# MoE weight streaming: a one-use tenth landing buffer overlaid on dead attention storage, new unit-to-slot bookkeeping, and a last weight unit loaded in two halves

A Trainium2 kernel in raw Bass, reviewed for correctness before it was run.

## The reference

~~~python
import jax, jax.numpy as jnp
from jax import lax
import numpy as np
D_MODEL = 1024
BATCH = 1
SEQ = 256
DEPTH = 2
N_A_LAYERS = DEPTH // 2
N_B_LAYERS = DEPTH - N_A_LAYERS
N_DENSE = (DEPTH + 1) // 2
N_MOE = DEPTH // 2
D_RNN = D_MODEL
RNN_BLOCKS = 8
RNN_BLOCK_W = D_RNN // RNN_BLOCKS
CONV_W = 4
LRU_C = 8.0
HEAD_DIM = 64
N_Q_HEADS = D_MODEL // HEAD_DIM
N_KV_HEADS = 4
GROUP = N_Q_HEADS // N_KV_HEADS
WINDOW = 128
BLOCK = 128
ROPE_THETA = 10000.0
D_FF = 3 * D_MODEL
N_EXPERTS = 8
TOP_K = 2
D_FF_EXPERT = 7 * D_MODEL // 2
EPS = 1e-6
F32 = jnp.float32
kernel_name = "hybrid_rglru_yoco_swa_sink_moe"
def rms_norm(x, g):
    x32 = x.astype(F32)
    y = x32 * lax.rsqrt(jnp.mean(x32 * x32, axis=-1, keepdims=True) + EPS)
    return (y * g.astype(F32)).astype(x.dtype)
def modulate(x, g, shift, scale):
    return rms_norm(x, g) * (1 + scale[:, None, :]) + shift[:, None, :]
def rope_tables(positions, dtype):
    inv = ROPE_THETA ** (-jnp.arange(0, HEAD_DIM, 2, dtype=F32) / HEAD_DIM)
    ang = positions.astype(F32)[..., None] * inv
    return jnp.cos(ang)[:, :, None, :].astype(dtype), jnp.sin(ang)[:, :, None, :].astype(dtype)
def rotary(x, cos, sin):
    x1, x2 = jnp.split(x, 2, axis=-1)
    return jnp.concatenate([x1 * cos - x2 * sin, x2 * cos + x1 * sin], axis=-1)
def rglru_mixer(h, w_in, conv_w, conv_b, gx_w, gx_b, ga_w, ga_b, lam, w_out):
    bsz, seq, _ = h.shape
    xb, yb = jnp.split(h @ w_in, 2, axis=-1)
    xp = jnp.pad(xb, ((0, 0), (CONV_W - 1, 0), (0, 0)))
    xc = conv_b + xp[:, 0:seq] * conv_w[0]
    for k in range(1, CONV_W):
        xc = xc + xp[:, k:k + seq] * conv_w[k]
    xblk = xc.reshape(bsz, seq, RNN_BLOCKS, RNN_BLOCK_W)
    r_gate = jax.nn.sigmoid((jnp.einsum('bsnc,ncd->bsnd', xblk, ga_w).reshape(bsz, seq, D_RNN) + ga_b).astype(F32))
    i_gate = jax.nn.sigmoid((jnp.einsum('bsnc,ncd->bsnd', xblk, gx_w).reshape(bsz, seq, D_RNN) + gx_b).astype(F32))
    log_a = -LRU_C * r_gate * jax.nn.softplus(-lam.astype(F32))
    a = jnp.exp(log_a)
    b = jnp.sqrt(-jnp.expm1(2.0 * log_a)) * (i_gate * xc.astype(F32))
    def combine(left, right):
        a1, b1 = left
        a2, b2 = right
        return a1 * a2, a2 * b1 + b2
    _, hs = lax.associative_scan(combine, (a, b), axis=1)
    return (hs.astype(h.dtype) * jax.nn.gelu(yb)) @ w_out
def band_mask(nblk):
    n = jnp.arange(nblk)[:, None, None]
    i = jnp.arange(BLOCK)[None, :, None]
    j = jnp.arange(2 * BLOCK)[None, None, :]
    s = n * BLOCK - BLOCK + j
    d = n * BLOCK + i - s
    return (d >= 0) & (d < WINDOW) & (s >= 0)
def shared_kv(x, c_act, kv_norm, kv_ada_w, kv_ada_b, w_kv, k_norm, cos, sin):
    bsz, seq, _ = x.shape
    shift, scale = jnp.split(c_act @ kv_ada_w + kv_ada_b, 2, axis=-1)
    h = modulate(x, kv_norm, shift, scale)
    k, v = jnp.split(h @ w_kv, 2, axis=-1)
    k = k.reshape(bsz, seq, N_KV_HEADS, HEAD_DIM)
    v = v.reshape(bsz, seq, N_KV_HEADS, HEAD_DIM)
    k = rotary(rms_norm(k, k_norm), cos, sin)
    nblk = seq // BLOCK
    def to_windows(t):
        tb = t.reshape(bsz, nblk, BLOCK, N_KV_HEADS, HEAD_DIM).transpose(1, 0, 2, 3, 4)
        prev = jnp.concatenate([jnp.zeros_like(tb[:1]), tb[:-1]], axis=0)
        return jnp.concatenate([prev, tb], axis=2)
    return to_windows(k), to_windows(v)
def swa_sink_attention(h, w_q, q_norm, sinks, w_o, k_win, v_win, mask, cos, sin):
    bsz, seq, _ = h.shape
    nblk = seq // BLOCK
    q = (h @ w_q).reshape(bsz, seq, N_Q_HEADS, HEAD_DIM)
    q = rotary(rms_norm(q, q_norm), cos, sin)
    qb = q.reshape(bsz, nblk, BLOCK, N_KV_HEADS, GROUP, HEAD_DIM).transpose(1, 0, 2, 3, 4, 5)
    sink = sinks.astype(F32).reshape(N_KV_HEADS, GROUP)
    scale = HEAD_DIM ** -0.5
    def block_attn(args):
        qi, ki, vi, mi = args
        s = jnp.einsum('bqkgd,bskd->bkgqs', qi, ki).astype(F32) * scale
        s = jnp.where(mi[None, None, None], s, -jnp.inf)
        sink_col = jnp.broadcast_to(sink[None, :, :, None, None], s.shape[:-1] + (1,))
        p = jax.nn.softmax(jnp.concatenate([s, sink_col], axis=-1), axis=-1)[..., :-1]
        return jnp.einsum('bkgqs,bskd->bqkgd', p.astype(vi.dtype), vi)
    o = lax.map(block_attn, (qb, k_win, v_win, mask))
    o = o.transpose(1, 0, 2, 3, 4, 5).reshape(bsz, seq, N_Q_HEADS * HEAD_DIM)
    return o @ w_o
def swiglu(h, w_gu, w_down):
    g, u = jnp.split(h @ w_gu, 2, axis=-1)
    return (jax.nn.silu(g) * u) @ w_down
def moe_swiglu(h, w_router, w_gu, w_down):
    bsz, seq, d = h.shape
    t = h.reshape(-1, d)
    logits = (t @ w_router).astype(F32)
    top_v, top_i = lax.top_k(logits, TOP_K)
    top_w = jax.nn.softmax(top_v, axis=-1)
    gates = jnp.sum(jax.nn.one_hot(top_i, N_EXPERTS, dtype=F32) * top_w[..., None], axis=1)
    out = jnp.zeros_like(t)
    for e in range(N_EXPERTS):
        out = out + gates[:, e:e + 1].astype(t.dtype) * swiglu(t, w_gu[e], w_down[e])
    return out.reshape(bsz, seq, d)
def setup_inputs(seed: int = 0) -> dict:
    key = jax.random.key(seed)
    ks = iter(jax.random.split(key, 40))
    nrm = lambda shape, s: jax.random.normal(next(ks), shape, F32) * s
    gain = lambda shape: 1.0 + 0.05 * jax.random.normal(next(ks), shape, F32)
    D = D_MODEL
    x = nrm((BATCH, SEQ, D), 1.0)
    c = nrm((BATCH, D), 1.0)
    offs = jax.random.randint(next(ks), (BATCH, 1), 0, 1024, dtype=jnp.int32)
    positions = (offs + jnp.arange(SEQ, dtype=jnp.int32)[None, :]).astype(jnp.int32)
    ada_w = nrm((DEPTH, D, 6 * D), 0.1 * D ** -0.5)
    ada_b = nrm((DEPTH, 6 * D), 0.02)
    mix_norm = gain((DEPTH, D))
    ffn_norm = gain((DEPTH, D))
    a_w_in = nrm((N_A_LAYERS, D, 2 * D_RNN), D ** -0.5)
    a_conv_w = nrm((N_A_LAYERS, CONV_W, D_RNN), CONV_W ** -0.5)
    a_conv_b = nrm((N_A_LAYERS, D_RNN), 0.02)
    a_gx_w = nrm((N_A_LAYERS, RNN_BLOCKS, RNN_BLOCK_W, RNN_BLOCK_W), RNN_BLOCK_W ** -0.5)
    a_gx_b = nrm((N_A_LAYERS, D_RNN), 0.02)
    a_ga_w = nrm((N_A_LAYERS, RNN_BLOCKS, RNN_BLOCK_W, RNN_BLOCK_W), RNN_BLOCK_W ** -0.5)
    a_ga_b = nrm((N_A_LAYERS, D_RNN), 0.02)
    u = jax.random.uniform(next(ks), (N_A_LAYERS, D_RNN), F32, 0.9, 0.999)
    sig = u ** (1.0 / LRU_C)
    a_lambda = jnp.log(sig) - jnp.log1p(-sig)
    a_w_out = nrm((N_A_LAYERS, D_RNN, D), D_RNN ** -0.5)
    kv_norm = gain((D,))
    kv_ada_w = nrm((D, 2 * D), 0.1 * D ** -0.5)
    kv_ada_b = nrm((2 * D,), 0.02)
    w_kv = nrm((D, 2 * N_KV_HEADS * HEAD_DIM), D ** -0.5)
    k_norm = gain((HEAD_DIM,))
    b_w_q = nrm((N_B_LAYERS, D, N_Q_HEADS * HEAD_DIM), D ** -0.5)
    b_q_norm = gain((N_B_LAYERS, HEAD_DIM))
    b_sinks = nrm((N_B_LAYERS, N_Q_HEADS), 1.0)
    b_w_o = nrm((N_B_LAYERS, N_Q_HEADS * HEAD_DIM, D), (N_Q_HEADS * HEAD_DIM) ** -0.5)
    f_w_gu = nrm((N_DENSE, D, 2 * D_FF), D ** -0.5)
    f_w_down = nrm((N_DENSE, D_FF, D), D_FF ** -0.5)
    m_router = nrm((N_MOE, D, N_EXPERTS), D ** -0.5)
    m_w_gu = nrm((N_MOE, N_EXPERTS, D, 2 * D_FF_EXPERT), D ** -0.5)
    m_w_down = nrm((N_MOE, N_EXPERTS, D_FF_EXPERT, D), D_FF_EXPERT ** -0.5)
    return {"x": x, "c": c, "positions": positions, "ada_w": ada_w, "ada_b": ada_b,
            "mix_norm": mix_norm, "ffn_norm": ffn_norm, "a_w_in": a_w_in, "a_conv_w": a_conv_w,
            "a_conv_b": a_conv_b, "a_gx_w": a_gx_w, "a_gx_b": a_gx_b, "a_ga_w": a_ga_w,
            "a_ga_b": a_ga_b, "a_lambda": a_lambda, "a_w_out": a_w_out, "kv_norm": kv_norm,
            "kv_ada_w": kv_ada_w, "kv_ada_b": kv_ada_b, "w_kv": w_kv, "k_norm": k_norm,
            "b_w_q": b_w_q, "b_q_norm": b_q_norm, "b_sinks": b_sinks, "b_w_o": b_w_o,
            "f_w_gu": f_w_gu, "f_w_down": f_w_down, "m_router": m_router, "m_w_gu": m_w_gu,
            "m_w_down": m_w_down}
def reference(x, c, positions, ada_w, ada_b, mix_norm, ffn_norm, a_w_in, a_conv_w, a_conv_b,
              a_gx_w, a_gx_b, a_ga_w, a_ga_b, a_lambda, a_w_out, kv_norm, kv_ada_w, kv_ada_b,
              w_kv, k_norm, b_w_q, b_q_norm, b_sinks, b_w_o, f_w_gu, f_w_down, m_router,
              m_w_gu, m_w_down):
    cos, sin = rope_tables(positions, x.dtype)
    c_act = jax.nn.silu(c)
    mask = band_mask(x.shape[1] // BLOCK)
    k_win = None
    v_win = None
    for l in range(DEPTH):
        mod = c_act @ ada_w[l] + ada_b[l]
        sh1, sc1, g1, sh2, sc2, g2 = jnp.split(mod, 6, axis=-1)
        if l < N_A_LAYERS:
            h = modulate(x, mix_norm[l], sh1, sc1)
            y = rglru_mixer(h, a_w_in[l], a_conv_w[l], a_conv_b[l], a_gx_w[l], a_gx_b[l],
                            a_ga_w[l], a_ga_b[l], a_lambda[l], a_w_out[l])
        else:
            if l == N_A_LAYERS:
                k_win, v_win = shared_kv(x, c_act, kv_norm, kv_ada_w, kv_ada_b, w_kv, k_norm, cos, sin)
            bi = l - N_A_LAYERS
            h = modulate(x, mix_norm[l], sh1, sc1)
            y = swa_sink_attention(h, b_w_q[bi], b_q_norm[bi], b_sinks[bi], b_w_o[bi],
                                   k_win, v_win, mask, cos, sin)
        x = x + (1 + g1[:, None, :]) * y
        h = modulate(x, ffn_norm[l], sh2, sc2)
        if l % 2 == 0:
            y = swiglu(h, f_w_gu[l // 2], f_w_down[l // 2])
        else:
            y = moe_swiglu(h, m_router[l // 2], m_w_gu[l // 2], m_w_down[l // 2])
        x = x + (1 + g2[:, None, :]) * y
    return x
_drawn_inputs = setup_inputs
def setup_inputs(seed=0):
    import zlib
    import numpy as np
    out = dict(_drawn_inputs(seed))
    spreads = {}
    factors = {'a_gx_b': 4.029, 'a_ga_b': 19.016, 'b_sinks': 21.918, 'k_norm': 3.33, 'b_q_norm': 8.0}
    for name, (base, spread) in spreads.items():
        noise = np.random.default_rng([zlib.crc32(name.encode()), seed]).standard_normal(out[name].shape)
        drawn = base * np.exp(spread * noise) if base else spread * noise
        out[name] = __import__('jax').numpy.asarray(drawn.astype(out[name].dtype))
    for name, factor in factors.items():
        out[name] = (out[name] * factor).astype(out[name].dtype)
    return out
~~~

## The kernel before

This version passed the check below.

Parts that the change does not touch are left out, as marked.

~~~python
import math
from contextlib import ExitStack
import concourse.bass as bass
from concourse import mybir
F32 = mybir.dt.float32
I32 = mybir.dt.int32
F32R = mybir.dt.float32r
BF16 = mybir.dt.bfloat16
ALU = mybir.AluOpType
ACT = mybir.ActivationFunctionType
AX = mybir.AxisListType
P = 128
D = 1024
SEQ = 256
KC = D // P
NB = SEQ // P
D_FF = 3 * D
FE = 7 * D // 2
E = 8
HD = 64
NH = D // HD
NKV = 4
EPS = 1e-6
LRU_C = 8.0
CAP = 96
NBLK = -(-SEQ // CAP)
RING = 7
WB = 4
SLOT = 4096
UC = 512
PAIRS_DENSE = D_FF // (2 * P)
TB = 32
TBLKS = CAP // TB
SW = FE // 2
SUPERS = FE // SW
ROWS = SW // P
SEG = SW // 4
PER_SET = 8
UNITS = 3 * SUPERS * PER_SET
BIG = 2 * SW
SLOTS = 9
JOB_SLOTS = 16
FIRST = 0
SORTED = E - 1
SLOT_RANK = (0, 3, 4, 1, 5, 6, 2)
FEW = 3
CAP_FEW = 64
BLOCKS = [TBLKS] + [2 if r < FEW else TBLKS for r in SLOT_RANK]
ROW_TURN, ROW_ADD = 3, 6
ADD_STEP = 4
NEG = -1e30
TWO_PI = (6.28125, 0.0019350051879882812, 3.019916050561733e-07)
# ... lines 53 to 58 left out
def build(nc, x, c, positions, inv_freq, ada_w, ada_b, mix_norm, ffn_norm, a_w_in, a_conv_w, a_conv_b,
# ... lines 60 to 62 left out
    with ctx:
        def sb(name, shape, dt=F32):
            return ctx.enter_context(nc.sbuf_tensor(name, shape, dt))
        def sem(name):
            return ctx.enter_context(nc.semaphore(name))
# ... lines 68 to 70 left out
        A = sb("A", [P, KC, SEQ])
# ... lines 72 to 85 left out
        mask = sb("mask", [P, 3 * P])
        iota = sb("iota", [P, NBLK * CAP])
        rms = sb("rms", [P, SEQ])
        rstd = sb("rstd", [P, SEQ])
# ... lines 90 to 99 left out
        qg = sb("qg", [P, HD])
        sinks = sb("sinks", [P, NH])
        half_pi = sb("half_pi", [P, 1])
        ssq = sb("ssq", [P, 2, 8])
        mx = sb("mx", [P, NH, 2])
        nm = sb("nm", [P, NH, 2])
        sm = sb("sm", [P, NH, 2])
        es = sb("es", [P, NH, 2])
        rt_w = sb("rt_w", [P, KC, E])
        rt = sb("rt", [P, 12, NB, E + 1])
# ... lines 110 to 116 left out
        psum = ctx.enter_context(nc.psum_tensor("psum", [P, 8, 512], F32))
        bank = [psum[:, i, :] for i in range(8)]
        with ExitStack() as region:
            def shared(name, shape, dt=F32):
                return region.enter_context(nc.sbuf_tensor(name, shape, dt))
            H = shared("H", [P, KC, SEQ])
            G = shared("G", [P, KC, SEQ])
            B = shared("B", [P, KC, SEQ])
            C = shared("C", [P, KC, SEQ])
            Dd = shared("Dd", [P, KC, SEQ])
            dup = shared("dup", [P, 1024])
            spare = shared("spare", [P, 1024])
            rtmp = shared("rtmp", [P, UC])
            kT = shared("kT", [P, NKV, SEQ])
            vt = shared("vt", [P, NB, NKV * HD])
            sqb = shared("sqb", [P, 2, UC])
            qw = shared("qw", [P, 2, UC])
        with ExitStack() as region:
            dhi = shared("dhi", [P, WB, 1024], F32R)
            fh = shared("fh", [P, KC, SEQ], F32R)
            fl = shared("fl", [P, KC, SEQ], F32R)
            dlo = shared("dlo", [P, WB, 1024], F32R)
            gh = shared("gh", [P, 2, 2, SEQ], F32R)
            gl = shared("gl", [P, 2, 2, SEQ], F32R)
        with ExitStack() as region:
            xe = shared("xe", [P, 2, KC, CAP])
            sg = shared("sg", [P, SUPERS, 3, SEG])
            hT = shared("hT", [P, 2, ROWS, CAP])
            y_low = shared("y_low", [P, D], F32R)
            acc = shared("acc", [P, NB, D])
            selT_r = shared("selT_r", [P, SEQ], F32R)
            with ExitStack() as in_turn:
                late_acc = in_turn.enter_context(nc.sbuf_tensor("late_acc", [P, 2, UC], F32))
            with ExitStack() as in_turn:
                y_high = in_turn.enter_context(nc.sbuf_tensor("y_high", [P, D], F32R))
            orow = shared("orow", [P, D])
            ring_more = shared("ring_more", [P, 2 * SW])
            pick = shared("pick", [P, NB, E, CAP])
        ada_acc = lambda v: (sqb if v % 4 < 2 else qw)[:, v % 2, :]
        cpad = dup[:, 0:32 * KC].rearrange("p (k m) -> p k m", k=KC)
        cpad_late = spare[:, 768:1024].rearrange("p (k m) -> p k m", k=KC)
        iota_i = rtmp[:, 0:NBLK * CAP].bitcast(I32)
        cosq = spare[:, 0:NB * HD].rearrange("p (b d) -> p b d", b=NB)
        sinq = spare[:, NB * HD:2 * NB * HD].rearrange("p (b d) -> p b d", b=NB)
        kdup = dup[:, :].rearrange("p (b h t d) -> p b h t d", b=NB, h=NKV, t=2)
        pa_rows, pb_rows = B[:, 0, 0:P], B[:, 0, P:2 * P]
        flat = lambda t: t[:, :, :].rearrange("p k n -> p (k n)")
        Pb = [part.rearrange("p (b n) -> p b n", b=2) for part in (
            flat(Dd)[:, 0:6 * P], flat(Dd)[:, 6 * P:12 * P], flat(C)[:, 0:6 * P])]
        PT = flat(G)[:, 0:12 * P].rearrange("p (b n) -> p b n", b=4)
        htok = A[:, :, :].rearrange("p k n -> p (k n)").rearrange("p (b n) -> p b n", b=NB)
        xin = Dd[:, :, :].rearrange("p k n -> p (k n)").rearrange("p (b n) -> p b n", b=NB)
        rt_aff = H[:, 0, 0:KC * E].rearrange("p (k e) -> p k e", k=KC)
        rt_shift = H[:, 0, KC * E:KC * E + E]
        squared = flat(B)[:, 0:UC]
        row_sq = sm[:, 0:NB, :]
        row_ms, row_rms, row_rstd = mx[:, 0, :], mx[:, 1, :], mx[:, 2, :]
        g2row = xT[:, 0:4, :].rearrange("p k n -> p (k n)")
        y = xT[:, 4:8, :].rearrange("p k n -> p (k n)")
        sel = mask[:, 0:NB * CAP].rearrange("p (b n) -> p b n", b=NB)
        selg = rms[:, 0:NB * CAP].rearrange("p (b n) -> p b n", b=NB)
        selT = rstd[0:CAP, :]
        back = silu[:, :, :].rearrange("p b n -> p (b n)")
        square = lambda i: rt[:, 0:7, :, :].rearrange("p a b e -> p (a b e)")[
            :, i * SORTED * SORTED:(i + 1) * SORTED * SORTED].rearrange("p (s e) -> p s e", s=SORTED)
        less, chosen = square(0), square(1)
        slot_rank, place, order_i = tg[:, 0, 1:E], rank[:, 1, 0, 1:E], tok_i[:, 0, 1:E]
        gates, pos, msk = rt[:, 9, :, 0:E], rt[:, 10, :, 0:E], rt[:, 11, :, 0:E]
        CA_BIAS, CA_MIX = 0, 112
        CB = P
        CB_FFN, CB_KVN, CB_CONVW, CB_CONVB, CB_GXB, CB_GAB, CB_LAM, CB_C = (
            CB, CB + 16, CB + 24, CB + 56, CB + 64, CB + 72, CB + 80, CB + 88)
        NB_ROWS = 96
# ... lines 190 to 192 left out
        ring_full = [sem(f"ring_full{i}") for i in range(RING)]
        unit_full = [sem(f"unit_full{i}") for i in range(JOB_SLOTS)]
        consts = sem("consts")
        par_tp = sem("par_tp")
# ... lines 197 to 312 left out
        orow_out = sem("orow_out")
        def moe_part(gu, down, kind, c):
            if kind == "d":
                t, h = c // 4, c % 4
# ... lines 317 to 319 left out
            return gu[c * P:(c + 1) * P, c0:c0 + FE]
        def job_raw(slot):
            return ring_all[:, SW * slot:SW * slot + SW]
        def job_pair(gu, down, kind, t, c, i):
            at = SW * (i % JOB_SLOTS)
            dst = ring_all[:, at:at + 2 * SW]
# ... lines 326 to 350 left out
        ACC_FULL_AT = {T: T // 2 + 1 for T in range(10)}
        ADA_IN_DENSE = 15
        ADA_ROWS = 4
        TURNED = range(10, 26)
# ... lines 355 to 372 left out
        job_sets = list(job_order())
        def used_up_to(kind, e, units=PER_SET):
            return 2 * (PER_SET * moe_sets.index((kind, e)) + units)
        def step_order(pairs):
# ... lines 377 to 382 left out
        DSTEPS = len(dense_steps)
# ... lines 384 to 386 left out
        def ada_summed_by(t):
            return [v for n, (p, _) in enumerate(dense_steps) for v, k in ada_ops_beside(n)
                    if k == KC - 1 and dense_pair_time(n) == t]
        def ada_events():
            sum_at, turn_at = {}, {}
# ... lines 392 to 402 left out
        ADA_LATE = [v for v in range(10, 10 + ADA_IN_DENSE) if ada_turn_at_step.get(v, DSTEPS) >= DSTEPS]
        def ada_unit(v):
            w, v0 = (ada_w[0], 0) if v < 12 else (kv_ada_w, 12) if v < 16 else (ada_w[1], 16)
            unit(("ada", v), cols_of(w, (v - v0) * UC), ada_used(v))
        def in_unit(i):
            unit(("in", i), cols_of(a_w_in[0], i * UC), (xb_full if i < 2 else yb_full, 2 * (i % 2) + 2))
        def out_unit(i):
            unit(("out", i), cols_of(a_w_out[0], i * UC), (out_full, 2 * i + 2))
        for v in range(4):
            ada_unit(v)
# ... lines 413 to 434 left out
        unit("kv", cols_of(w_kv, 0), task_end(1))
        ada_unit(25)
        for i in range(2):
            unit(("q", i), cols_of(b_w_q[0], i * UC), task_end(3 + 2 * i))
        for v in (27, 26):
            unit(("ada", v), cols_of(ada_w[1], (v - 16) * UC), (late_mm, 28 - v))
        for i in range(2):
            unit(("o", i), cols_of(b_w_o[0], i * UC), (o_full, 2 * i + 2))
        U0 = len(units)
        full_at, sofar = [], [0] * RING
        for u in range(U0):
            s = (u - U0) % RING
            sofar[s] += 16 * len(units[u])
            full_at.append((s, sofar[s]))
        assert PER_SET * len(job_sets) == UNITS and UNITS % JOB_SLOTS == 0 and 2 * len(moe_sets) == E * len(job_sets)
        def unit_at(n):
            return 16 * (n // SLOTS + 1)
        three = [b == TBLKS for b in BLOCKS]
        y_moves = [sum(TBLKS if m else 1 for m in three[:e]) for e in range(E + 1)]
        per_job = 16 * UNITS // JOB_SLOTS
        def job_full(slot, i):
            loaded = -(-(E * UNITS // 2 - slot) // SLOTS) if slot < SLOTS else 0
            return 16 * loaded - E * per_job + 16 * (i // JOB_SLOTS + 1)
        moe_place = [*range(5), 8, *range(5, 8)]
        def slot_free(n):
            if n >= SLOTS:
                return [(unit_used, 2 * (n - SLOTS + 1))]
            at = moe_place[n]
            if at == 8:
                return [(pv_mm, NH // 2)]
            first, last = BIG * at // SLOT, (BIG * at + BIG - 1) // SLOT
            return [last_use[U0 - RING + s] for s in range(first, last + 1)]
        acc_tasks = 6
        ACC_FREE_AT = {T: T // 2 + 1 for T in range(6)}
        def after(eng, sem, v):
            if not isinstance(v, int) or v > 0:
                eng.wait_ge(sem, v)
        def wait_free(eng, T):
            eng.wait_ge(acc_free[T % 2], ACC_FREE_AT[T])
        def more_jobs(eng, job, **how):
            reg = eng.alloc_register(f"job_{eng.engine.name}")
            eng.reg_mov(reg, E)
            most = eng.value_load(cnt_i[0:1, E:E + 1], min_val=0, max_val=SEQ)
            with eng.If(most > CAP):
                with eng.Fori(0, E) as e:
                    n = eng.value_load(cnt_i[0:1, bass.ds(e, 1)], min_val=0, max_val=SEQ)
                    with eng.If(n > CAP):
                        for b in range(1, NBLK):
                            j = eng.snap(reg, min_val=E, max_val=E * NBLK)
                            job(j, e, b, **how)
                            eng.reg_add(reg, reg, 1)
        def dense_raw(t, part):
            row = part if part < 4 else 2 * (t % 2) + part - 4
            s = full_at[name_of[("gu", t) if part < 4 else ("down", t // 2)]][0]
            return ring[s][:, 1024 * row:1024 * (row + 1)]
        def moe_raw(slot):
            at = moe_place[slot]
            return ring_all[:, BIG * at:BIG * at + BIG] if at < 8 else ring_more[:, :]
        late_bank = lambda v: bank[0 if v == 26 else 7]
        gate_banks, up_banks = psum[:, 0:3, :], psum[:, 3:6, :]
        half_banks = lambda t: psum[:, 3 * t:3 * t + 3, :]
        y_banks = psum[:, 6:8, :].rearrange("p b n -> p (b n)")
        y_sums = lambda e: y_banks if e < E - 1 else psum[:, 0:2, :].rearrange("p b n -> p (b n)")
        listed = rank[:, 2, :, :]
        pieces = [(n, i) for i in range(2) for n in range(NB)]
        picked = lambda e, k: psum[:, 6 + k // 4, (k % 4) * CAP:(k % 4) * CAP + TB * BLOCKS[e]]
        side_bank = lambda T: bank[(0, 1, 6, 7)[T]]
        gate_bank = lambda k: bank[(4, 5)[k % 2]]
        out_half = lambda a: bank[(4, 5, 0, 1)[a // 2]][:, SEQ * (a % 2):SEQ * (a % 2) + SEQ]
        stat_bank = lambda q: bank[6 if q == 1 else 4]
        ada_bank = lambda v: bank[2 + v % 2]
        row_bank = lambda v: bank[6 + v % 2]
# ... lines 507 to 512 left out
        CONSTS = 15 + SORTED
# ... lines 514 to 519 left out
        ROWS_ON_SP = 5
        block = ctx.enter_context(nc.Block())
        @block.sync
        def _(sp):
            sp.dma_start(xin[:, 0:NB, :], x[0].rearrange("(b p) n -> p b n", p=P)).then_inc(x_in, 16)
            for dst, r, src in rows[:ROWS_ON_SP]:
                v = src.rearrange("(r n) -> r n", n=P)
                sp.dma_start(dst[r:r + v.shape[0], :], v).then_inc(par_in, 16)
            for u, parts in enumerate(units):
                s = full_at[u][0]
                if u >= RING:
                    sp.wait_ge(*last_use[u - RING])
                for dst, src in parts:
                    sp.dma_start(dst(ring[s]), src).then_inc(ring_full[s], 16)
                if u == RING - 1:
                    with nc.allow_non_contiguous_dma(reason="256 positions, one per partition"):
                        sp.dma_start(pos_i[:, :], positions[0].rearrange("(b p) -> p b", p=P)).then_inc(misc_in, 16)
                    sp.dma_start(inv_bc[:, :], inv_freq.to_broadcast([P, HD // 2])).then_inc(misc_in, 16)
                    sp.dma_start(kg[:, :], k_norm[None, :].to_broadcast([P, HD])).then_inc(misc_in, 16)
                    sp.dma_start(qg[:, :], b_q_norm.to_broadcast([P, HD])).then_inc(misc_in, 16)
                    sp.dma_start(sinks[:, :], b_sinks.to_broadcast([P, NH])).then_inc(misc_in, 16)
                    sp.dma_start(rt_w[:, :, :], m_router[0].rearrange("(k p) e -> p k e", p=P)).then_inc(misc_in, 16)
            taken = {FIRST: (m_w_gu[0][FIRST], m_w_down[0][FIRST])}
            def weights_of(e):
                if e not in taken:
                    if e == 1:
                        sp.wait_ge(order_ready, 1)
                    at = sp.value_load(order_i[0:1, e - 1:e], min_val=0, max_val=E - 1)
                    taken[e] = (m_w_gu[0][bass.ds(at, 1)].rearrange("o r n -> (o r) n"),
                                m_w_down[0][bass.ds(at, 1)].rearrange("o r n -> (o r) n"))
                return taken[e]
            for s, (kind, e) in enumerate(moe_sets):
                for c in range(PER_SET):
                    n = PER_SET * s + c
                    for free in slot_free(n):
                        sp.wait_ge(*free)
                    sp.dma_start(moe_raw(n % SLOTS), moe_part(*weights_of(e), kind, c)).then_inc(unit_full[n % SLOTS], 16)
            for p, (n, i) in enumerate(pieces):
                cols_of_i = slice(512 * i, 512 * i + 512)
                sp.wait_ge(added, len(pieces) * (E - 1) + p + 1)
                sp.dma_start(out[0][n * P:(n + 1) * P, cols_of_i], acc[:, n, cols_of_i]).then_inc(out_set, 16)
            def job(j, e, blk=0):
                sp.wait_ge(out_set, 16 * len(pieces))
                gu = m_w_gu[0][bass.ds(e, 1)].rearrange("o r n -> (o r) n")
                down = m_w_down[0][bass.ds(e, 1)].rearrange("o r n -> (o r) n")
                for s, (kind, t) in enumerate(job_sets):
                    for c in range(0, PER_SET, 2):
                        i = PER_SET * s + c
                        sp.wait_ge(unit_used, j * UNITS + (i - JOB_SLOTS + 2))
                        dst, src = job_pair(gu, down, kind, t, c, i)
                        sp.dma_start(dst, src).then_inc(unit_full[i % JOB_SLOTS], 16)
                for n in range(NB):
                    rows_n = out[0][n * P:(n + 1) * P, :]
                    if n:
                        sp.wait_ge(orow_out, j * 32 + (16 * n - 32 * E))
                    sp.dma_start(orow[:, :], rows_n).then_inc(orow_in, 16)
                    sp.wait_ge(orow_done, j * 4 + (2 * n + 2 - 4 * E))
                    sp.dma_start(rows_n, orow[:, :]).then_inc(orow_out, 16)
            sp.wait_ge(cnt_ready, 1)
            more_jobs(sp, job)
            sp.wait_ge(out_set, 16 * len(pieces))
        @block.gpsimd
        def _(pool):
# ... lines 583 to 598 left out
            for i, (sign, op) in enumerate(((1, ALU.is_ge), (-1, ALU.is_gt), (1, ALU.is_ge))):
                m = mask[:, i * P:(i + 1) * P]
                do(nc.gpsimd.affine_select(out=m, in_=m, compare_op=op, fill=NEG, base=0,
                                           pattern=[[-sign, P]], channel_multiplier=sign))
            do(nc.gpsimd.iota(iota_i[:, :], pattern=[[1, NBLK * CAP]], base=0, channel_multiplier=0))
            do(nc.gpsimd.tensor_copy(iota[:, :], iota_i[:, :]))
            for s in range(SORTED):
# ... lines 606 to 608 left out
            for e in range(E):
                for n in range(NB):
                    nc.gpsimd.tensor_scalar(pick[:, n, e, :], iota[:, 0:CAP], listed[:, n, e:e + 1], None,
                                            ALU.is_equal).then_inc(pick_ready, 1)
        @block.scalar
        def _(act):
            step = Signal(act_step)
            def then(ins, signal=None):
                s = signal or step
                s.up(ins)
                act.wait_ge(s.sem, s.n)
            for dst, r, src in rows[ROWS_ON_SP:]:
                v = src.rearrange("(r n) -> r n", n=P)
                act.dma_start(dst[r:r + v.shape[0], :], v).then_inc(par_in, 16)
            act.wait_ge(consts, CONSTS)
            h_sig, sqs, rmss = Signal(h_done), Signal(sq_done), Signal(rms_done)
# ... lines 625 to 708 left out
            def dense_hi(n):
                t, part = dense_steps[n]
                if part == 0 or (part == 4 and t % 2 == 0):
                    slot, at = full_at[name_of[("gu", t) if part == 0 else ("down", t // 2)]]
                    act.wait_ge(ring_full[slot], at)
                if n >= WB:
                    act.wait_ge(dense_used, n - WB + 1)
# ... lines 716 to 798 left out
            def copy_p(p):
                act.wait_ge(pT_mm, p + 1)
                if p >= 2:
                    act.wait_ge(pv_mm, p - 1)
                then(nc.scalar.activation(PT[:, 2 * (p % 2):2 * (p % 2) + 2, :], psum[:, 4:6, 0:3 * P], ACT.Copy), pt)
            exps(0)
# ... lines 805 to 858 left out
            def silu_of(e, t):
                act.wait_ge(unit_used, used_up_to("g", e))
                if e:
                    act.wait_ge(hT_ready, SUPERS * (e - 1) + t + 1)
                n = TBLKS if three[e] else 2
                nc.scalar.activation(sg[:, t, 0:n, :], half_banks(t)[:, 0:n, 0:SEG], ACT.Silu).then_inc(silu_ready, 1)
            def last_quarter(b, signal, banks=y_banks):
                return nc.scalar.activation(y[TB * b:TB * b + TB, 768:1024], banks[96:128, 256 * b:256 * b + 256],
                                            ACT.Copy).then_inc(signal, 1)
            def y_out(e):
                act.wait_ge(unit_used, used_up_to("d", e))
                after(act, add_mm, len(pieces) * e)
                if not three[e]:
                    nc.scalar.activation(y[0:CAP_FEW, 512:1024], y_sums(e)[CAP_FEW:P, 0:512], ACT.Copy).then_inc(y_moved, 1)
                    return
                for b in range(TBLKS):
# ... lines 875 to 889 left out
            def job_silu(q, g_end):
                act.wait_ge(unit_used, g_end)
                act.wait_ge(hT_ready, q)
                nc.scalar.activation(sg[:, 0, :, :], gate_banks[:, :, 0:SEG], ACT.Silu).then_inc(silu_ready, 1)
            def job(j, e, blk=0):
                take(j * 2 + (3 - 2 * E))
                for s, (kind, t) in enumerate(job_sets):
                    if kind == "g":
                        job_silu(j * SUPERS + t, j * UNITS + PER_SET * (s + 1))
                act.wait_ge(unit_used, j * UNITS + UNITS)
                nc.scalar.activation(y[0:CAP, 0:768], y_banks[0:CAP, 0:768], ACT.Copy).then_inc(y_plain, 1)
                for b in range(TBLKS):
                    last_quarter(b, y_plain)
                act.wait_ge(selT_mm, j + (1 - E))
                nc.scalar.activation(selT, bank[7][0:CAP, 0:SEQ], ACT.Copy).then_inc(selT_ready, 1)
            act.wait_ge(cnt_ready, 1)
            more_jobs(act, job)
        @block.vector
        def _(dve):
# ... lines 909 to 931 left out
            def ada_chunk(v, k):
                slot, at = full_at[name_of[("ada", v)]]
                w = ring[slot][:, 0:KC * UC].rearrange("p (k n) -> p k n", k=KC)[:, k, :]
                if k == 0:
                    if v >= 4:
                        dve.wait_ge(ada_mm, v - 3)
                    dve.wait_ge(ring_full[slot], at)
                    then(v_.tensor_scalar(ada_acc(v), w, cact[:, 0:1], None, ALU.mult))
                else:
# ... lines 941 to 1204 left out
            def copy_o(p):
                dve.wait_ge(pv_mm, p + 1)
                then(v_.tensor_copy(A[:, p, :], heads_bank[:, 0:SEQ]), oe)
            scores(0)
# ... lines 1209 to 1222 left out
            R = lambda i: rt[:, i, :, 0:E]
# ... lines 1224 to 1267 left out
            def product(e, t):
                dve.wait_ge(unit_used, used_up_to("u", e))
                dve.wait_ge(silu_ready, SUPERS * e + t + 1)
                n = TBLKS if three[e] else 2
                v_.tensor_tensor(sg[:, t, 0:n, :], sg[:, t, 0:n, :], half_banks(t)[:, 0:n, 0:SEG],
                                 ALU.mult).then_inc(hs_ready, 1)
            def job_product(q, u_end):
                dve.wait_ge(unit_used, u_end)
                dve.wait_ge(silu_ready, q + 1)
                v_.tensor_tensor(sg[:, 0, :, :], sg[:, 0, :, :], up_banks[:, :, 0:SEG], ALU.mult).then_inc(hs_ready, 1)
            def turn_hidden(t, q, half=0):
                dve.wait_ge(hs_ready, q + 1)
# ... lines 1280 to 1293 left out
            def turn_sums(e, t):
                if e:
                    dve.wait_ge(unit_used, used_up_to("d", e - 1, 4 * (t + 1)))
                if three[e]:
                    turn_hidden(t, SUPERS * e + t, t)
# ... lines 1299 to 1337 left out
            def y_scale(e):
                dve.wait_ge(unit_used, used_up_to("d", e))
                after(dve, add_mm, len(pieces) * e)
                n, c = (CAP, 768) if three[e] else (CAP_FEW, 512)
                v_.tensor_tensor(y[0:n, 0:c], y_sums(e)[0:n, 0:c], g2row[0:n, 0:c], ALU.mult).then_inc(y_ready, 1)
                dve.wait_ge(y_moved, y_moves[e + 1])
                v_.tensor_tensor(y[0:n, c:1024], y[0:n, c:1024], g2row[0:n, c:1024], ALU.mult).then_inc(y_ready, 1)
# ... lines 1345 to 1407 left out
        def _(pe):
            mm = nc.tensor.matmul
            def transposed(dst, src, i=ident):
                return nc.tensor.transpose(dst, src, i)
            half_ones = ones[:, :].bitcast(BF16)[:, None, :].to_broadcast([P, 2, 2 * P])
# ... lines 1413 to 1434 left out
            def acc_bank():
                T = tasks[0]
# ... lines 1437 to 1642 left out
            def scores(p):
                if p:
                    pe.wait_ge(sc_evac, p)
                pe.wait_ge(qkT_done, 4 if p < NH // 4 else 6)
                g = 2 * p // (NH // NKV)
                for j in range(2):
# ... lines 1649 to 1664 left out
            def values(p):
# ... lines 1666 to 1672 left out
                for j in range(2):
# ... lines 1674 to 1677 left out
                    last = mm(o[:, P:2 * P], v1, p_[:, 2 * P:3 * P], start=False, stop=True)
                last.then_inc(pv_mm, 1)
            def late_rows(v):
                w = columns(("ada", v))
# ... lines 1682 to 1738 left out
            values(NH // 2 - 1)
            pe.wait_ge(sc_evac, NH // 2)
            for i in range(3):
                for k in (6, 7):
# ... lines 1743 to 1768 left out
            def gather(g):
                pe.wait_ge(sel_ready, g + 1)
                for k in range(KC):
                    for n in range(NB):
                        last = mm(bank[6 + k // 4][:, (k % 4) * CAP:(k % 4 + 1) * CAP],
                                  htok[:, n, k * P:(k + 1) * P], sel[:, n, :], start=n == 0, stop=n == NB - 1)
                    if k % 4 == 3:
# ... lines 1776 to 1782 left out
            def turn_pick(e):
                rows_of = TB * BLOCKS[e]
                pe.wait_ge(pick_ready, NB * E)
                pe.wait_ge(hs_ready, SUPERS * min(e + 3, E))
                after(pe, added, len(pieces) * e)
                for n in range(NB):
# ... lines 1789 to 1805 left out
            def pick_rows(e):
# ... lines 1807 to 1815 left out
                last.then_inc(rows_mm, 1)
            def in_step(banks, b, k, w, few=False):
                first, last = k == 0, k == KC - 1
                block = lambda n: xe[:, b, k, TB * n:TB * n + TB]
                for seg in range(2 if few else TBLKS):
                    for g in range(4):
                        if few:
                            n, c0 = g % 2, SEG * (2 * (g // 2) + seg)
                        else:
                            n, c0 = (g, SEG * seg) if g < TBLKS else (seg, SEG * g)
                        ins = mm(banks[TB * g:TB * g + TB, seg, 0:SEG], block(n), w[:, c0:c0 + SEG], start=first,
                                 stop=last, skip_group_check=True)
                return ins
            def y_pieces(few):
                if few:
                    return [(g, 0, 512, g % 2, 512 * (g // 2)) for g in range(4)]
                return [*[(j, 0, 512, j, 0) for j in range(TBLKS)], *[(TBLKS, 256 * r, 256, r, 768) for r in range(2)],
                        *[(j, 512, 256, j, 512) for j in range(TBLKS)], (TBLKS, 512, 256, 2, 768)]
            def down_step(t, i, raw, wide, few=False, sums=y_banks):
                begins, last = t == 0 and i == 0, t == SUPERS - 1 and i == ROWS - 1
                for g, o0, n, b, c0 in y_pieces(few):
                    whole = n == 256 or (D * i + c0) // wide == (D * i + c0 + 256) // wide
                    for part in range(1 if whole else 2):
                        size = n if whole else 256
                        at = D * i + c0 + 256 * part
                        ins = mm(sums[TB * g:TB * g + TB, o0 + 256 * part:o0 + 256 * part + size],
                                 hT[:, t, i, TB * b:TB * b + TB], raw(at // wide)[:, at % wide:at % wide + size],
                                 start=begins and part == 0 and o0 in (0, 512), stop=last, skip_group_check=True)
                return ins
            gather(0)
            def arrive(n):
                pe.wait_ge(unit_full[n % SLOTS], unit_at(n))
            for s, (kind, e) in enumerate(moe_sets):
                n0, few = PER_SET * s, not three[e]
                if kind == "d":
                    if e + 2 < E:
                        pe.wait_ge(xe_scaled, e + 2)
                    if e == E - 1:
                        pe.wait_ge(hs_ready, SUPERS * E)
                        pe.wait_ge(added, len(pieces) * (e - 1))
                    elif e:
                        pe.wait_ge(y_ready, 2 * e)
                    for t in range(SUPERS):
                        pe.wait_ge(hT_ready, SUPERS * e + t + 1)
                        for i in range(ROWS):
                            for c in range(-(-2 * i // 7), (2 * i + 1) // 7 + 1):
                                arrive(n0 + 4 * t + c)
                            last = down_step(t, i, lambda c: moe_raw((n0 + 4 * t + c) % SLOTS), BIG, few, y_sums(e))
                            if (2 * i + 2) // 7 > 2 * i // 7:
                                last.then_inc(unit_used, 2)
                            if t == 0 and i == ROW_TURN and e:
                                turn_pick(e - 1)
                            if e and i == ROW_ADD and t == (1 if e == E - 1 else 0):
                                add_rows_of(e - 1)
                            if t == 1 and i == ROWS - 3 and e == E - 1:
                                turn_pick(e)
                    continue
                if kind == "g":
                    if e == 0:
                        pe.wait_ge(counts_read, 1)
                        pe.wait_ge(xrow_done, 2 * NB)
                    else:
                        pe.wait_ge(xe_scaled, e)
                    if e > 2:
                        pe.wait_ge(added, len(pieces) * (e - 2))
                elif e < E - 1:
                    pick_rows(e + 1)
                for k in range(KC):
                    arrive(n0 + k)
                    if s == 0 and k % 4 == 0:
                        pe.wait_ge(xe_ready, 1 + k // 4)
                    for t in range(SUPERS):
                        if k == 0 and kind == "u":
                            pe.wait_ge(silu_ready, SUPERS * e + t + 1)
                        elif k == 0 and e:
                            pe.wait_ge(hs_ready, SUPERS * (e - 1) + t + 1)
                        last = in_step(half_banks(t), e % 2, k, moe_raw((n0 + k) % SLOTS)[:, SW * t:SW * t + SW], few)
                    last.then_inc(unit_used, 2)
                if kind == "u" and e == 0:
                    g2_rows()
            def job(j, e, blk=0):
                def arrive(i):
                    if i % 2 == 0:
                        pe.wait_ge(unit_full[i % JOB_SLOTS], j * per_job + job_full(i % JOB_SLOTS, i))
                gather(j + (1 - E))
                for s, (kind, t) in enumerate(job_sets):
                    n0 = PER_SET * s
                    if kind == "g":
                        if t == 0:
                            pe.wait_ge(xe_ready, 2 * j + (4 - 2 * E))
                        pe.wait_ge(silu_ready, j * SUPERS + t)
                    elif kind == "u":
                        pe.wait_ge(hs_ready, j * SUPERS + t)
                    else:
                        pe.wait_ge(hT_ready, j * SUPERS + (t + 1))
                    if kind == "d":
                        for i in range(ROWS):
                            for c in range(-(-4 * i // 7), (4 * i + 3) // 7 + 1):
                                arrive(n0 + c)
                            last = down_step(t, i, lambda c: job_raw((n0 + c) % JOB_SLOTS), SW)
                            if (4 * i + 4) // 7 > 4 * i // 7:
                                last.then_inc(unit_used, 1)
                        continue
                    for k in range(KC):
                        arrive(n0 + k)
                        banks = gate_banks if kind == "g" else up_banks
                        in_step(banks, 0, k, job_raw((n0 + k) % JOB_SLOTS)).then_inc(unit_used, 1)
                pe.wait_ge(y_plain, j * 4 + (4 - 4 * E))
                pe.wait_ge(selg_ready, j + (1 - E))
                for b in range(NB):
                    last = transposed(bank[7][0:CAP, b * P:(b + 1) * P], selg[:, b, :], ident[:, :])
                last.then_inc(selT_mm, 1)
                pe.wait_ge(selT_ready, j + (1 - E))
                for n in range(NB):
                    for i in range(2):
                        mm(bank[(2, 3, 6, 7)[2 * n + i]][:, :], selT[:, n * P:(n + 1) * P],
                           y[0:CAP, 512 * i:512 * i + 512], start=True, stop=True).then_inc(back_mm, 1)
            add_rows_of(E - 1)
            pe.wait_ge(added, len(pieces) * E)
            more_jobs(pe, job)
NAMES = ["x", "c", "positions", "inv_freq", "ada_w", "ada_b", "mix_norm", "ffn_norm", "a_w_in", "a_conv_w", "a_conv_b",
         "a_gx_w", "a_gx_b", "a_ga_w", "a_ga_b", "a_lambda", "a_w_out", "kv_norm", "kv_ada_w", "kv_ada_b", "w_kv",
         "k_norm", "b_w_q", "b_q_norm", "b_sinks", "b_w_o", "f_w_gu", "f_w_down", "m_router", "m_w_gu", "m_w_down"]
def kernel(**inputs):
    import numpy as np
    import concourse.bacc as bacc
    from concourse.bass_utils import run_bass_kernel_spmd
    inv = (np.float32(10000.0) ** (-np.arange(0, HD, 2, dtype=np.float32) / np.float32(HD))).astype(np.float32)
    nc = bacc.Bacc("TRN2", target_bir_lowering=False, num_devices=1)
    arrays, args = {}, []
    for name in NAMES:
        a = np.ascontiguousarray(inv[None, :] if name == "inv_freq" else inputs[name])
        arrays[f"in_{name}"] = a
        args.append(nc.dram_tensor(f"in_{name}", a.shape, mybir.dt.from_np(a.dtype), kind="ExternalInput").ap())
    args.append(nc.dram_tensor("out_0", (1, SEQ, D), F32, kind="ExternalOutput").ap())
# ... lines 1951 to 1954 left out
~~~

## The change

The change lets the weight stream run one unit further ahead before the first expert starts. Unit 9 gets its own buffer, `ring_once`, laid over storage that is dead after attention and is not needed by `hT` and `y_low` until later; from then on units rotate through the nine old slots, shifted by one. The scratch output `squared` moves out of the overlaid area. The very last down-projection unit is loaded as two half-width DMAs, so that the final rows can start on the first half while the second is still arriving.

~~~diff
--- before.py
+++ after.py
@@ -138,8 +138,11 @@
             dlo = shared("dlo", [P, WB, 1024], F32R)
             gh = shared("gh", [P, 2, 2, SEQ], F32R)
             gl = shared("gl", [P, 2, 2, SEQ], F32R)
         with ExitStack() as region:
+            shared("below_ring_once", [P, 2 * KC * CAP + SUPERS * 3 * SEG])
+            ring_once = shared("ring_once", [P, BIG])
+        with ExitStack() as region:
             xe = shared("xe", [P, 2, KC, CAP])
             sg = shared("sg", [P, SUPERS, 3, SEG])
             hT = shared("hT", [P, 2, ROWS, CAP])
             y_low = shared("y_low", [P, D], F32R)
@@ -167,9 +170,9 @@
         htok = A[:, :, :].rearrange("p k n -> p (k n)").rearrange("p (b n) -> p b n", b=NB)
         xin = Dd[:, :, :].rearrange("p k n -> p (k n)").rearrange("p (b n) -> p b n", b=NB)
         rt_aff = H[:, 0, 0:KC * E].rearrange("p (k e) -> p k e", k=KC)
         rt_shift = H[:, 0, KC * E:KC * E + E]
-        squared = flat(B)[:, 0:UC]
+        squared = flat(Dd)[:, 0:UC]
         row_sq = sm[:, 0:NB, :]
         row_ms, row_rms, row_rstd = mx[:, 0, :], mx[:, 1, :], mx[:, 2, :]
         g2row = xT[:, 0:4, :].rearrange("p k n -> p (k n)")
         y = xT[:, 4:8, :].rearrange("p k n -> p (k n)")
@@ -446,20 +449,25 @@
             s = (u - U0) % RING
             sofar[s] += 16 * len(units[u])
             full_at.append((s, sofar[s]))
         assert PER_SET * len(job_sets) == UNITS and UNITS % JOB_SLOTS == 0 and 2 * len(moe_sets) == E * len(job_sets)
+        ONCE, LAST_UNIT, LAST_ROW = SLOTS, E * UNITS // 2 - 1, 12
+        def slot_of(n):
+            return n if n <= ONCE else (n - 1) % SLOTS
         def unit_at(n):
-            return 16 * (n // SLOTS + 1)
+            return 16 if n <= ONCE else 16 * ((n - 1) // SLOTS + 1)
         three = [b == TBLKS for b in BLOCKS]
         y_moves = [sum(TBLKS if m else 1 for m in three[:e]) for e in range(E + 1)]
         per_job = 16 * UNITS // JOB_SLOTS
         def job_full(slot, i):
-            loaded = -(-(E * UNITS // 2 - slot) // SLOTS) if slot < SLOTS else 0
+            loaded = sum(slot_of(n) == slot for n in range(LAST_UNIT + 1)) + (slot == slot_of(LAST_UNIT))
             return 16 * loaded - E * per_job + 16 * (i // JOB_SLOTS + 1)
         moe_place = [*range(5), 8, *range(5, 8)]
         def slot_free(n):
-            if n >= SLOTS:
-                return [(unit_used, 2 * (n - SLOTS + 1))]
+            if n > ONCE:
+                return [(unit_used, 2 * (n - SLOTS + (n >= ONCE + 1 + SLOTS)))]
+            if n == ONCE:
+                return [(pv_mm, NH // 2)]
             at = moe_place[n]
             if at == 8:
                 return [(pv_mm, NH // 2)]
             first, last = BIG * at // SLOT, (BIG * at + BIG - 1) // SLOT
@@ -487,8 +495,10 @@
             row = part if part < 4 else 2 * (t % 2) + part - 4
             s = full_at[name_of[("gu", t) if part < 4 else ("down", t // 2)]][0]
             return ring[s][:, 1024 * row:1024 * (row + 1)]
         def moe_raw(slot):
+            if slot == ONCE:
+                return ring_once[:, :]
             at = moe_place[slot]
             return ring_all[:, BIG * at:BIG * at + BIG] if at < 8 else ring_more[:, :]
         late_bank = lambda v: bank[0 if v == 26 else 7]
         gate_banks, up_banks = psum[:, 0:3, :], psum[:, 3:6, :]
@@ -552,9 +562,14 @@
                 for c in range(PER_SET):
                     n = PER_SET * s + c
                     for free in slot_free(n):
                         sp.wait_ge(*free)
-                    sp.dma_start(moe_raw(n % SLOTS), moe_part(*weights_of(e), kind, c)).then_inc(unit_full[n % SLOTS], 16)
+                    dst, src = moe_raw(slot_of(n)), moe_part(*weights_of(e), kind, c)
+                    if n < LAST_UNIT:
+                        sp.dma_start(dst, src).then_inc(unit_full[slot_of(n)], 16)
+                    else:
+                        sp.dma_start(dst[:, 0:SW], src[:, 0:SW]).then_inc(unit_full[slot_of(n)], 16)
+                        sp.dma_start(dst[:, SW:BIG], src[:, SW:BIG]).then_inc(unit_full[slot_of(n)], 16)
             for p, (n, i) in enumerate(pieces):
                 cols_of_i = slice(512 * i, 512 * i + 512)
                 sp.wait_ge(added, len(pieces) * (E - 1) + p + 1)
                 sp.dma_start(out[0][n * P:(n + 1) * P, cols_of_i], acc[:, n, cols_of_i]).then_inc(out_set, 16)
@@ -1843,9 +1858,9 @@
                                  start=begins and part == 0 and o0 in (0, 512), stop=last, skip_group_check=True)
                 return ins
             gather(0)
             def arrive(n):
-                pe.wait_ge(unit_full[n % SLOTS], unit_at(n))
+                pe.wait_ge(unit_full[slot_of(n)], unit_at(n))
             for s, (kind, e) in enumerate(moe_sets):
                 n0, few = PER_SET * s, not three[e]
                 if kind == "d":
                     if e + 2 < E:
@@ -1859,9 +1874,11 @@
                         pe.wait_ge(hT_ready, SUPERS * e + t + 1)
                         for i in range(ROWS):
                             for c in range(-(-2 * i // 7), (2 * i + 1) // 7 + 1):
                                 arrive(n0 + 4 * t + c)
-                            last = down_step(t, i, lambda c: moe_raw((n0 + 4 * t + c) % SLOTS), BIG, few, y_sums(e))
+                            if e == E - 1 and t == 1 and i == LAST_ROW:
+                                pe.wait_ge(unit_full[slot_of(LAST_UNIT)], unit_at(LAST_UNIT) + 16)
+                            last = down_step(t, i, lambda c: moe_raw(slot_of(n0 + 4 * t + c)), BIG, few, y_sums(e))
                             if (2 * i + 2) // 7 > 2 * i // 7:
                                 last.then_inc(unit_used, 2)
                             if t == 0 and i == ROW_TURN and e:
                                 turn_pick(e - 1)
@@ -1888,9 +1905,9 @@
                         if k == 0 and kind == "u":
                             pe.wait_ge(silu_ready, SUPERS * e + t + 1)
                         elif k == 0 and e:
                             pe.wait_ge(hs_ready, SUPERS * (e - 1) + t + 1)
-                        last = in_step(half_banks(t), e % 2, k, moe_raw((n0 + k) % SLOTS)[:, SW * t:SW * t + SW], few)
+                        last = in_step(half_banks(t), e % 2, k, moe_raw(slot_of(n0 + k))[:, SW * t:SW * t + SW], few)
                     last.then_inc(unit_used, 2)
                 if kind == "u" and e == 0:
                     g2_rows()
             def job(j, e, blk=0):
~~~

## The check

The check is the build for the chip, then a run in the instruction-level simulator with its race detector on. The run must end, and the outputs must be finite and agree with the reference within bounds. The ways it can end:

A. it passes
B. a data race: two accesses to the same memory (SBUF, PSUM or DRAM) that nothing orders, a PSUM bank conflict among them
C. a semaphore race: a wait that different increments can meet, or an increment or clear that is not ordered with a wait and can change what the wait sees
D. deadlock or hang: instructions wait on each other for ever, whether the build finds the cycle, the simulator stops, or the run times out
E. NaN or inf turns up in an output or on the way
F. wrong values: finite, but they differ from the reference by more than the check allows
G. a read of memory that was never written or still holds another tile's data, or an access out of bounds
H. the build refuses the kernel: no space, an operand or instruction that the hardware rules do not allow, or a check of the builder such as low-precision accumulation
I. the chip stops the program with an error

## The review, before the run

**Slot arithmetic, safe.** `slot_of` sends units 0..9 to slots 0..9, unit 10 to slot 0, unit 18 to 8 and unit 19 to 0. `unit_at` gives 16, 32, 32 and 48 for units 9, 10, 18 and 19, which matches the loads per slot.

**Reuse of slots, safe.** Unit 10 replaces unit 0 and waits for `unit_used` 2. Unit 18 replaces unit 8 and waits for 18. Unit 19 replaces unit 10 and waits for 2·(10+1)=22. Unit 191 replaces 182 and waits for 366 = 2·183. PE consumes units in order and adds 2 for each.

**`ring_once` placement, safe as far as shown.**
- `below_ring_once` is 1536+2688=4224 words, so the buffer covers words 4224..7808. In the first region that is `B` from column 128 and `C` up to 1664. In the MoE region it is all of `hT` and the first 896 words of `y_low`.
- `Pb[2]` lies in `C`. The wait `(pv_mm, NH // 2)` follows all its transposes. SP has also already waited for the last `o` unit's use, because of unit 8.
- Unit 9 belongs to the second set, k=1. `hT` is written after `product`, which waits for `used_up_to("u", e)`. `y_low` comes after a down set.

**`squared`, some doubt.** `flat(Dd)[:, 0:UC]` is words 8192..8704, and `acc` starts at 7936, so it covers `acc[:, 0, 256:768]`. This is harmless only if every square is done before `acc` receives the residual rows. `xrow_done` is awaited only after `gather(0)`, which suggests that the `acc` copies come late. The code is not shown.

**Jobs, safe.** `job_full` counts slot 9 once and adds one for the split load. Jobs wait only on even slots, and `slot_of(191)` is 1.

**Rows of the split, safe.** Unit 191 covers words 10752..14336 of its half, and its first half ends at 12544. Row 11 ends at 12288. Row 12 crosses 12544, so `LAST_ROW = 12` is the right row for the second wait.

**Semaphore of the split: least trusted.** Both halves are issued back to back by SP, and both end in `.then_inc(unit_full[slot_of(n)], 16)`, which is `unit_full[1]`.
- That slot has had 21 loads before (units 1, 11, 20, …, 182), so it stands at 336.
- The two DMAs add 16 each, for a total of 368.
- PE first runs `arrive(191)`, which waits for `unit_at(191)` = 16·(190//9+1) = 352, and then reads the first half in rows 10 and 11. Only at row 12 does it wait for 368.
- At 352 either DMA may have supplied the 16. On the chip a mixture of both may have done so, since each DMA is counted by up to 16 engines that finish independently.
- Issue from one queue does not order the completions. The Trainium skill's "DMA: Bandwidth & Descriptors" says that completion is not FIFO per issuing engine. It warns against two in-flight DMAs sharing a semaphore, because the later one's increments can fill the earlier one's count.
- Nothing between the two `dma_start` calls waits, so the increments are unordered with each other, and 352 does not identify the first half.

Elsewhere in the visible code this does not happen. `ring_full` takes several DMAs but is awaited at the unit's total. `out_set` is awaited at 64. Each older `unit_full` slot has one load in flight. Giving the second half a spare semaphore, such as `unit_full[15]` with the job count adjusted, would remove the ambiguity.

A simulator that treats one queue's completions as ordered would let this through, and the values would then be right.

**Numerics and build, safe.** Arithmetic is unchanged. `src[:, 0:SW]` is an ordinary slice. `unit_full` has 16 entries, so index 9 exists. No wait on `ring_once` closes a cycle.

Chances: A 29%, B 12%, C 48%, D 1%, E 1%, F 5%, G 2%, H 1%, I 1%.

Forecast: C

## The result

The version failed with a semaphore race.

~~~text
SemaphoreRace: PE (I-13001) waits for semaphore $111 unit_full1 >= 352, which can be met by SP (I-1311) (incremented it to 352) and also by SP (I-1316) (incremented it to 368): on hardware the wait may pass after either.
~~~

## The repair

A later version passed the same check. Against the failing version:

~~~diff
--- before.py
+++ after.py
@@ -453,19 +453,19 @@
         ONCE, LAST_UNIT, LAST_ROW = SLOTS, E * UNITS // 2 - 1, 12
         def slot_of(n):
             return n if n <= ONCE else (n - 1) % SLOTS
         def unit_at(n):
             return 16 if n <= ONCE else 16 * ((n - 1) // SLOTS + 1)
         three = [b == TBLKS for b in BLOCKS]
         y_moves = [sum(TBLKS if m else 1 for m in three[:e]) for e in range(E + 1)]
         per_job = 16 * UNITS // JOB_SLOTS
         def job_full(slot, i):
-            loaded = sum(slot_of(n) == slot for n in range(LAST_UNIT + 1)) + (slot == slot_of(LAST_UNIT))
+            loaded = sum(slot_of(n) == slot for n in range(LAST_UNIT + 1)) + (slot == ONCE + 1)
             return 16 * loaded - E * per_job + 16 * (i // JOB_SLOTS + 1)
         moe_place = [*range(5), 8, *range(5, 8)]
         def slot_free(n):
             if n > ONCE:
                 return [(unit_used, 2 * (n - SLOTS + (n >= ONCE + 1 + SLOTS)))]
             if n == ONCE:
                 return [(pv_mm, NH // 2)]
             at = moe_place[n]
             if at == 8:
@@ -562,19 +562,19 @@
                 for c in range(PER_SET):
                     n = PER_SET * s + c
                     for free in slot_free(n):
                         sp.wait_ge(*free)
                     dst, src = moe_raw(slot_of(n)), moe_part(*weights_of(e), kind, c)
                     if n < LAST_UNIT:
                         sp.dma_start(dst, src).then_inc(unit_full[slot_of(n)], 16)
                     else:
                         sp.dma_start(dst[:, 0:SW], src[:, 0:SW]).then_inc(unit_full[slot_of(n)], 16)
-                        sp.dma_start(dst[:, SW:BIG], src[:, SW:BIG]).then_inc(unit_full[slot_of(n)], 16)
+                        sp.dma_start(dst[:, SW:BIG], src[:, SW:BIG]).then_inc(unit_full[ONCE + 1], 16)
             for p, (n, i) in enumerate(pieces):
                 cols_of_i = slice(512 * i, 512 * i + 512)
                 sp.wait_ge(added, len(pieces) * (E - 1) + p + 1)
                 sp.dma_start(out[0][n * P:(n + 1) * P, cols_of_i], acc[:, n, cols_of_i]).then_inc(out_set, 16)
             def job(j, e, blk=0):
                 sp.wait_ge(out_set, 16 * len(pieces))
                 gu = m_w_gu[0][bass.ds(e, 1)].rearrange("o r n -> (o r) n")
                 down = m_w_down[0][bass.ds(e, 1)].rearrange("o r n -> (o r) n")
                 for s, (kind, t) in enumerate(job_sets):
@@ -1870,19 +1870,19 @@
                         pe.wait_ge(added, len(pieces) * (e - 1))
                     elif e:
                         pe.wait_ge(y_ready, 2 * e)
                     for t in range(SUPERS):
                         pe.wait_ge(hT_ready, SUPERS * e + t + 1)
                         for i in range(ROWS):
                             for c in range(-(-2 * i // 7), (2 * i + 1) // 7 + 1):
                                 arrive(n0 + 4 * t + c)
                             if e == E - 1 and t == 1 and i == LAST_ROW:
-                                pe.wait_ge(unit_full[slot_of(LAST_UNIT)], unit_at(LAST_UNIT) + 16)
+                                pe.wait_ge(unit_full[ONCE + 1], 16)
                             last = down_step(t, i, lambda c: moe_raw(slot_of(n0 + 4 * t + c)), BIG, few, y_sums(e))
                             if (2 * i + 2) // 7 > 2 * i // 7:
                                 last.then_inc(unit_used, 2)
                             if t == 0 and i == ROW_TURN and e:
                                 turn_pick(e - 1)
                             if e and i == ROW_ADD and t == (1 if e == E - 1 else 0):
                                 add_rows_of(e - 1)
                             if t == 1 and i == ROWS - 3 and e == E - 1:
                                 turn_pick(e)
~~~

## Which parts matter

Each of these was run through the same check:

- only the part of the repair at lines 462 to 462 (from `loaded = sum(slot_of(n) == slot for n in range(LAST_UNIT + 1)) + (slot`) of the failing version: failed with a semaphore race, as before
- only the part of the repair at lines 571 to 571 (from `sp.dma_start(dst[:, SW:BIG], src[:, SW:BIG]).then_inc(unit_full[slot_o`) of the failing version: deadlocked ("DeadlockException: Deadlock detected! / simulate(): machine quiescent with 37 timeline(s) still parked — deadlock: /   core 0 I-13015: parked on DeviceAcquire { device: Engine { engine: PE, component: WAIT_STAGE }, role: OTHER, parts: DeviceParts { mask: 65535, mode: 0 } }")
- only the part of the repair at lines 1879 to 1879 (from `pe.wait_ge(unit_full[slot_of(LAST_UNIT)], unit_at(LAST_UNIT) + 16)`) of the failing version: failed with a semaphore race, as before
- the repair without its part at lines 462 to 462 (from `loaded = sum(slot_of(n) == slot for n in range(LAST_UNIT + 1)) + (slot`) of the failing version: passed the check
- the repair without its part at lines 571 to 571 (from `sp.dma_start(dst[:, SW:BIG], src[:, SW:BIG]).then_inc(unit_full[slot_o`) of the failing version: failed with a semaphore race, as before
- the repair without its part at lines 1879 to 1879 (from `pe.wait_ge(unit_full[slot_of(LAST_UNIT)], unit_at(LAST_UNIT) + 16)`) of the failing version: deadlocked ("DeadlockException: Deadlock detected! / simulate(): machine quiescent with 37 timeline(s) still parked — deadlock: /   core 0 I-13015: parked on DeviceAcquire { device: Engine { engine: PE, component: WAIT_STAGE }, role: OTHER, parts: DeviceParts { mask: 65535, mode: 0 } }")

## Why

**The fault.** The last weight unit, 191, is loaded by two DMAs that end in the same increment:

`sp.dma_start(dst[:, 0:SW], src[:, 0:SW]).then_inc(unit_full[slot_of(n)], 16)`
`sp.dma_start(dst[:, SW:BIG], src[:, SW:BIG]).then_inc(unit_full[slot_of(n)], 16)`

`slot_of(191)` is 190 % 9 = 1. Slot 1 was loaded 21 times before, by unit 1 and by units 11, 20, …, 182, so `unit_full[1]` stands at 336. The first half raises it to 352 and the second to 368. These are the two increments the tool names, I-1311 and I-1316.

**The wait.** In the last down set n0 is 184. With t = 1, c = 3 gives unit 191. The range over c contains 3 only at row i = 10, so `arrive(191)` runs once. It waits for `unit_at(191)` = 16·(190//9+1) = 352, which is the wait the tool names.

PE then reads the first half in the tail of row 10 and in row 11. Only at row 12 does it wait for 368. SP issues both DMAs with no wait between them, so their completions are not ordered. If the second half completes first, it supplies the 16 that brings the count to 352. The wait is meant to prove that the first half has landed, and it does not.

**The later wait.** The wait for 368 at row 12 is sound, since it needs both halves. It comes after rows 10 and 11 have already read, so it cannot protect them.

**What removes it.** Two lines of the repair belong together.

- Line 571 sends the second half's increment to `unit_full[ONCE + 1]`, which is slot 10. After that only the first half can raise `unit_full[1]` to 352. Every partial repair without this line still failed with the race.
- Line 1879 moves the row 12 wait to `pe.wait_ge(unit_full[ONCE + 1], 16)`.

Line 571 without line 1879 deadlocked, both alone and together with line 462. In code order, SP issues both halves and then goes on to its waits on `added`. PE reaches row 12 of the last down set and waits for `unit_full[1]` at 368. That semaphore now ends at 352, and the overflow jobs only increment even-numbered slots, so no instruction can supply the rest. PE is therefore waiting for an increment that does not exist, rather than for an engine that waits back on it.

This is a cure and does not merely silence the check. Each of the two waits now has exactly one DMA that can meet it.

**Line 462.** The repair without it passed, so it has no part in this fault. By the code it still matters to the overflow jobs. Slot 10 is even, and jobs wait on even slots. With line 571 in place, `unit_full[10]` already stands at 16 when jobs begin. Without line 462, the first job's wait at i = 10 is 8·48 + 0 − 8·48 + 16 = 16, which is met before its own load lands. No run above exposed this, and whether any job ran in the check is not shown. The old term counted slot 1, which no job waits on.

An odd spare slot, such as 11, with lines 571 and 1879 changed to match and the failing version's `(slot == slot_of(LAST_UNIT))` term left or dropped, should also do (not run). The repair's `(slot == ONCE + 1)` term would have to go, since it would count a load that slot 10 no longer gets.

## On a chip

Yes: the Trainium skill's "DMA: Bandwidth & Descriptors" says that a DMA's 16 counts come from engines that finish independently, and that with two DMAs in flight on one semaphore a wait can pass before the earlier one has fully landed, as was observed on trn2. By the code, PE could then use parts of unit 182's old weights in slot 1 for the tail of row 10 and for row 11, and the output would be wrong but finite.

## The review in hindsight

The review was right in letter and cause. The deciding step was to count slot 1's loads to 336, set 352 and 368 against the two waits, and conclude that "352 does not identify the first half". It backed this by noting that nothing between the two `dma_start` calls waits. The tool's message carries the same two numbers.

One part of the proposed remedy was harmless but not needed: "such as `unit_full[15]` with the job count adjusted". The same review had noted that jobs wait only on even slots, so slot 15 would have needed no adjustment. The adjustment matters only for an even spare such as the repair's slot 10.

The doubt over `squared` in `Dd` came to nothing in the check: the repair leaves that line as it is and passes.

## What to carry to other kernels

When one load is split into pieces that are in flight together so that a consumer can start early, check that each piece the consumer waits for separately has its own semaphore. A wait for the total on a shared count needs every piece, provided nothing else can add to that count before the wait passes, but a wait for part of it does not say which piece has landed, even when one queue issues both. Move the increment and its wait together: here moving the increment without the wait deadlocked. When a borrowed semaphore is used again later, correct the later base counts as well, because a passing run may not show that error.
